# A change to a kernel

A Trainium2 kernel in raw Bass. Each change is traced through the code before it is run; then its result is given, and at the end why.

## The inputs

From the reference program:

~~~python
D_MODEL = 1024
BATCH = 1
SEQ = 256
DEPTH = 2
D_MIX = D_MODEL
ATT_HEADS = 8
ATT_HD = 64
D_ATT = ATT_HEADS * ATT_HD
D_CONV = 256
CONV_GROUPS = 4
CONV_K = 31
D_RNN = 256
RNN_BLOCKS = 4
RNN_BD = D_RNN // RNN_BLOCKS
RNN_CONV_K = 4
RG_C = 8.0
Q_BLOCK = 128
EPS = 1e-6
Q0, Q1 = 0, D_ATT
K0, K1 = Q1, Q1 + D_ATT
V0, V1 = K1, K1 + D_ATT
F0, F1 = V1, V1 + ATT_HEADS
C0, C1 = F1, F1 + 2 * D_CONV
R0, R1 = C1, C1 + D_RNN
G0, G1 = R1, R1 + D_RNN
N_IN = G1
PEER_HEADS = 8
N_KEYS = 128
N_EXPERTS = N_KEYS * N_KEYS
D_KEY = 256
D_HALF = D_KEY // 2
TOPK = 16
TOK_CHUNK = 128
GRID_W = 64
CTX_LEN = 256
N_EVEN = (DEPTH + 1) // 2
N_ODD = DEPTH // 2
MIX_WIDTH = D_MODEL
DA_HEADS = 4
DA_DK = 64
DA_DV = 2 * DA_DK
MLA_HEADS = 4
MLA_NOPE = 128
MLA_ROPE = 64
MLA_V = 128
MLA_Q_LORA = 256
MLA_KV_LORA = 128
EV_IN = 3 * DA_HEADS * 2 * DA_DK + MLA_Q_LORA + MLA_KV_LORA + MLA_ROPE
NA_HEADS = 16
NA_DH = 64
NA_KH = 8
NA_KW = 16
D_FF = -(-8 * D_MODEL // (3 * 256)) * 256
def setup_inputs(seed=0):
    out = dict(first_inputs(seed))
    for name, value in second_inputs(seed + 1).items():
        if name != "x":
            out[name + "_2"] = value
    return out
def setup_inputs(seed=0):
    import zlib
    import numpy as np
    out = dict(_drawn_inputs(seed))
    spreads = {}
    factors = {'norm1_g': 4.226,
     'conv_dw_b': 3.557,
     'conv_ln_g': 5.264,
     'conv_ln_b': 5.631,
     'rg_b_r': 8.0,
     'rg_b_i': 8.0,
     'norm2_g': 4.131,
     'final_g': 5.522,
     'norm_mix_g_2': 3.751,
     'da_q_g_2': 7.094,
     'da_k_g_2': 8.0,
     'da_lq1_2': 64.0,
     'da_lk1_2': 64.0,
     'da_lq2_2': 8.0,
     'da_lk2_2': 8.0,
     'da_out_g_2': 3.143,
     'mla_q_a_g_2': 8.0,
     'mla_kv_a_g_2': 8.0,
     'mla_q_g_2': 8.0,
     'mla_k_g_2': 8.0,
     'mla_kr_g_2': 8.0,
     'na_q_g_2': 8.0,
     'na_k_g_2': 8.0,
     'na_rpb_2': 7.107}
    for name, (base, spread) in spreads.items():
        noise = np.random.default_rng([zlib.crc32(name.encode()), seed]).standard_normal(out[name].shape)
        drawn = base * np.exp(spread * noise) if base else spread * noise
        out[name] = __import__('jax').numpy.asarray(drawn.astype(out[name].dtype))
    for name, factor in factors.items():
        out[name] = (out[name] * factor).astype(out[name].dtype)
    return out
~~~

## The kernel

This version passes the check below. Parts that the changes do not touch are left out, as marked.

~~~python
import math
from contextlib import ExitStack
import numpy as np
import concourse.bass as bass
from concourse import mybir
F32 = mybir.dt.float32
F32R = mybir.dt.float32r
BF16 = mybir.dt.bfloat16
F16 = mybir.dt.float16
U32 = mybir.dt.uint32
ALU = mybir.AluOpType
ACT = mybir.ActivationFunctionType
AXX = mybir.AxisListType.X
P = 128
D = 1024
C = D // P
T = 256
T2 = 2 * T
L = 2
HEADS, HD = 8, 64
# ... lines 21 to 32 left out
FF = 2816
KF = FF // P
# ... lines 35 to 49 left out
NCAND = sum(a * b for _, a, b in RECTS)
SCORE_BANKS = (2, 3, 4, 7)
N_MOD = 48
N_FIN, N_FOUT = 2 * KF, KF
PROJ = [16, 24]
MOD0 = L * N1
SB = [MOD0, MOD0 + PROJ[0] + N_OUT + N_FIN + N_FOUT]
NTILES = SB[1] + PROJ[1] + N_OUT + N_FIN + N_FOUT
MOD_ORDER = (1, 0, 2, 3, 4, 5)
FFN_MODS = [3 if m in (4, 9, 14, 19) else 2 for m in range(KF)]
FFN_ENDS = [next(m for m in range(KF) if sum(FFN_MODS[:m + 1]) >= 8 * (i + 1)) for i in range(6)]
U_POOL = 18
POOL_TILES = [(l * N1 + N_IN + N_OUT, l * N1 + N_IN + N_OUT + N_WQ + U_POOL) for l in range(L)]
CONST = {}
_at = 0
def layer_constants(l):
    return [(f"{n}{l}", w) for n, w in (
# ... lines 67 to 69 left out
EARLY = [("gfin", C), ("cc", 2 * C), ("daq", 1), ("dak", 1), ("lq", 2), ("lk", 2), ("dao", 1),
         ("mqa", 2), ("mkva", 1), ("mqn", 1), ("mqr", 1), ("mk", 1), ("mkr", 1), ("naq", 1), ("nak", 1),
         ("pick", 4), ("ident", P), ("ones", P)] + layer_constants(0)
LATE = layer_constants(1) + [("half", P), ("rot", P), ("mask", P), ("iota", P), ("cos", T), ("sin", T)]
# ... lines 74 to 77 left out
NEARLY = sum(w for _, w in EARLY)
# ... lines 79 to 86 left out
def weight_stream(i):
# ... lines 88 to 98 left out
    for l in range(L):
# ... lines 100 to 108 left out
        f = i["ffn_w_in_2"][l].reshape(D, 2, KF, P).transpose(0, 2, 1, 3).reshape(D, 2 * FF)
        out.append(tiles(f))
        f = i["ffn_w_out_2"][l].reshape(KF // 2, 2, P, 2, 4, P).transpose(3, 0, 2, 1, 4, 5)
        out.append(f.reshape(KF, P, D))
# ... lines 113 to 213 left out
def build(nc, wts, mod_d, cst_d, keys_d, mla_d, bias_d, x_d, ctx_d, out_d, stop_after=None):
    ctx = ExitStack()
    with ctx:
# ... lines 217 to 219 left out
        def S(name):
            if name not in sems:
                sems[name] = ctx.enter_context(nc.semaphore(name))
            return sems[name]
        X = sb("X", [P, C, T2])
# ... lines 225 to 249 left out
        bank = [ctx.enter_context(nc.psum_tensor(f"bank{i}", [P, 512], F32)) for i in range(8)]
        XS = slice(T, T2)
        def k(name, a=0, b=None):
            at, w = CONST[name]
            return K[:, at + a:at + (w if b is None else b)]
# ... lines 255 to 277 left out
        sc = [area(3 * P) for _ in range(2)]
# ... lines 279 to 284 left out
        biasT = area(HEADS, 3 * P)
        Pm = [area(3 * P) for _ in range(2)]
        PT = [arena[:, i * 3 * P:(i + 1) * 3 * P] for i in range(2)]
        cT = area(2, HEADS)
# ... lines 289 to 336 left out
            return mod_sums[0 if g < 6 else 1 + g % 2]
        def mod_slot(n):
            return (mod_in_peer if n < 48 else mod_in_ffn)[n % 2]
        def mod_stage(g):
            return mod_sum(g)[:, 0, 0:2, :].rearrange("p a t -> p (a t)")
        def mod_banks(g):
            return (bank[2], bank[3]) if g < 6 or g == 11 else (bank[6], bank[5])
        mlaw = area(24 * P, at=hi0).rearrange("p (a b) -> p a b", b=P)
        top[0] = hi0 + C * T2 + 7 * C
        AT = [area(4, P) for _ in range(2)]
        sqd = [area(T2) for _ in range(2)]
        rtmp = [sqd[0][:, i * T:(i + 1) * T] for i in range(2)]
# ... lines 349 to 351 left out
        hid, sg = area(KF, T2, at=0), [area(T2) for _ in range(2)]
        Fh, Fl = FR[:, 0], FR[:, 1]
        assert 12288 >= KF * T2 + 2 * T2 and 12288 + 4 * MVF * T2 <= hi0
# ... lines 355 to 394 left out
        def pieces_of(name):
# ... lines 396 to 399 left out
            if name == "a1":
                return [(c, s_) for s_ in (1, 0) for c in range(C)]
            return [(c, s_) for c in range(C) for s_ in (0, 1)]
# ... lines 403 to 436 left out
        def _(pe):
# ... lines 438 to 461 left out
            def norm_spread(name):
                pe.wait_ge(S("norm_ri"), NORMS.index(name) + 1)
                for tb in range(blocks_of(name)):
                    m = mm(spread_bank(name)[:, tb * P:(tb + 1) * P], rr8[:, 2 * tb:2 * tb + 1].broadcast_to([P, P]), ident, True, True)
# ... lines 466 to 471 left out
            def final_spread():
                pe.wait_ge(S("norm_ri"), NORMS.index("fin") + 1)
                for side, b, sem in ((1, 4, "norm_bc"), (0, 5, "fin_bc")):
                    for tb in range(2):
                        a = 2 * tb + side
                        m = mm(bank[b][:, tb * P:(tb + 1) * P], rr8[:, a:a + 1].broadcast_to([P, P]), ident, True, True)
# ... lines 478 to 517 left out
            def mod_fold(g):
                pe.wait_ge(S("mod_mac"), 8 * (g + 1))
                after(pe, S("mod_out"), g)
                for half in range(2):
                    for u in range(4):
                        m = mm(mod_banks(g)[0][32 * u:32 * u + 32, half * T:(half + 1) * T], fold1[:, :],
                               mod_sum(g)[:, u // 2, 2 * (u % 2) + half, :], True, True)
                m.then_inc(S("mod_mm"), 1)
            def mod_turn(g):
                pe.wait_ge(S("mod_ev"), g + 1)
                for i in range(4):
                    m = mm(mod_banks(g)[1][:, 4 * i:4 * i + 4], mod_stage(g)[:, i * P:(i + 1) * P], k("pick"), True, True)
                m.then_inc(S("mod_tp"), 1)
# ... lines 531 to 536 stand in the diff
            Hx = (Hh[:, :, XS], Hl[:, :, XS])
            Hw = (Hh, Hl)
            pe.wait_ge(S("const_in"), 16)
            pe.wait_ge(S("lam_prod"), 1)
            mm(bank[6][:, 0:2], k("ones"), col[:, 60:62], True, True).then_inc(S("lam_mm"), 1)
            for l in range(L):
# ... lines 543 to 546 left out
                for m_ in range(16):
# ... lines 548 to 568 left out
                    if m_ == 12:
# ... lines 570 to 574 left out
                        m.then_inc(S("bc_mm"), 1)
# ... lines 576 to 578 left out
                    value_tile(t0 + 16 + n, n, 2, T, lambda tt: pe.wait_ge(S("proj_ev"), N_EV * l + 13 + tt))
                    if n in (1, 2):
                        gate_spread(l, n + 1)
# ... lines 582 to 591 stand in the diff
                for h in range(HEADS + 2):
                    if h + 1 < HEADS:
                        head_scores(h + 1)
# ... lines 595 to 606 left out
                    if 1 <= h <= HEADS:
# ... lines 608 to 611 left out
                        for i in range(3):
                            m = nc.tensor.transpose(bank[6 + g % 2][:, i * P:(i + 1) * P], Pm[g % 2][:, i * P:(i + 1) * P], ident)
# ... lines 614 to 661 left out
                for pi, (kind, q, qb) in enumerate(PHASES):
                    base = p0 + pi * EQ
                    after(pe, S("mod_out"), 3 * l + sum(p[0:2] in MOD_PEER for p in PHASES[:pi]))
# ... lines 665 to 738 left out
                pe.wait_ge(S("mod_out"), 3 * (l + 1))
# ... lines 740 to 794 left out
            for l in range(L):
# ... lines 796 to 965 left out
                for m_ in range(KF):
                    if m_ >= 2:
                        pe.wait_ge(S("hid"), KF * l + m_ - 1)
# ... lines 969 to 974 left out
                    if l == 0 and m_ - 1 in FFN_ENDS:
                        mod_fold(6 + FFN_ENDS.index(m_ - 1))
                    if l == 0 and m_ - 2 in FFN_ENDS:
                        mod_turn(6 + FFN_ENDS.index(m_ - 2))
                if l == 0:
                    pe.wait_ge(S("mod_out"), 11)
                for half in range(2):
                    for j in range(KF // 2):
                        n = half * (KF // 2) + j
                        w = high(b4 + n)
                        pe.wait_ge(S("mv_lo"), L * NKEY + KF * l + n + 1)
                        if n == 1:
                            pe.wait_ge(S("hid"), KF * (l + 1))
# ... lines 988 to 993 left out
                        for kk in range(2):
                            for m_ in range(4):
                                m = mm(bank[4 * (1 - half) + m_][:, 0:w_], w[:, 4 * kk + m_, :], Fh[:, 2 * (n % MVF) + kk, 0:w_],
                                       False, j == KF // 2 - 1 and kk == 1)
                        m.then_inc(S("tile_done"), 1)
                        if l == 0 and n == 2:
                            mod_fold(11)
                        if l == 0 and n == 4:
                            mod_turn(11)
                        if l == 0 and n == KF // 2 - 1:
                            pe.wait_ge(S("mod_out"), 12)
                        if l == 0 and half and 4 <= j < 8:
                            pe.wait_ge(S("res_ev"), C + 4)
                            norm_sums("a1", j - 4, 1)
        @block.scalar
        def _(act):
# ... lines 1010 to 1012 left out
            def norm_root(name):
# ... lines 1014 to 1016 left out
                if name == "fin":
                    sums, roots = (a.rearrange("p (a b) -> p a b", b=2) for a in (bank[7][:, 0:n], rt8[:, 0:n]))
                    nc.scalar.activation(roots[:, :, 1], sums[:, :, 1], ACT.Sqrt, bias=eps2[:, :], scale=1.0 / D)
                    nc.scalar.activation(roots[:, :, 0], sums[:, :, 0], ACT.Sqrt, bias=eps[:, :], scale=1.0 / D)\
                        .then_inc(S("norm_rt"), 1)
                    return
                nc.scalar.activation(rt8[:, 0:n], sums_bank(name)[:, 0:n], ACT.Sqrt, bias=eps[:, :], scale=1.0 / D)\
# ... lines 1024 to 1032 left out
            def norm_shift(l, name, sh, first=0, end=None):
                for n, (c, s_) in list(enumerate(pieces_of(name)))[first:end]:
                    act.wait_ge(S("h_mul"), MULS[name][0] + n + 1)
                    xs = slice(s_ * T, (s_ + 1) * T)
                    nc.scalar.activation(Hh[:, c, xs], sq2[:, c, xs], ACT.Identity, bias=modv[l][:, sh * C + c, s_:s_ + 1])\
# ... lines 1038 to 1052 left out
            def mod_evac(g):
                act.wait_ge(S("mod_mm"), g + 1)
                nc.scalar.copy(mod_stage(g), mod_banks(g)[0][:, :]).then_inc(S("mod_ev"), 1)
# ... lines 1056 to 1058 left out
            nc.scalar.activation(col[:, 62:64], bank[6][:, 0:2], ACT.Exp).then_inc(S("lam_exp"), 1)
            act.wait_ge(S("x_in"), 16)
            for l in range(L):
# ... lines 1062 to 1070 left out
                def evac(i, out, src, func=ACT.Copy, scale=1.0):
                    act.wait_ge(S("tile_done"), l * N1 + i + 1)
                    nc.scalar.activation(out, src, func, scale=scale).then_inc(S("proj_ev"), 1)
                    hi(l * N1 + i + LEAD)
                act.wait_ge(S("late_in"), 16)
                for i in range(16):
                    b = bank[i % 4][:, 0:T]
                    if i < 2:
                        evac(i, cvA[:, i, :], b)
                        if i == 1:
                            act.wait_ge(S("fz_ready"), l + 1)
                            nc.scalar.activation(fz[1][0:HEADS, :], fz[2][0:HEADS, :], ACT.Exp, scale=-1.0).then_inc(S("fexp"), 1)
                            act.wait_ge(S("lam_abs"), l + 1)
                            nc.scalar.activation(col[:, 2:4], col[:, 0:2], ACT.Exp, scale=-1.0).then_inc(S("lamexp"), 1)
# ... lines 1085 to 1092 left out
                    elif i < 12:
                        evac(i, qT[:, i - 8, :], b, scale=0.125)
                    else:
                        evac(i, kT[:, i - 12, :], b)
                    if i == 13:
                        act.wait_ge(S("loga"), l + 1)
                        nc.scalar.activation(aa[:, :, :], la[:, :, :], ACT.Exp).then_inc(S("rnn_exp"), 1)
                        nc.scalar.activation(th[:, :, :], la[:, :, :], ACT.Tanh, scale=-1.0).then_inc(S("rnn_exp"), 1)
# ... lines 1101 to 1103 left out
                    if i == 11:
                        act.wait_ge(S("rg_mm"), l + 1)
                        for c in range(2):
                            nc.scalar.activation(rg[:, c, :], bank[5][:, c * T:(c + 1) * T], ACT.Sigmoid,
                                                 bias=k(f"br{l}", c, c + 1))
# ... lines 1109 to 1121 stand in the diff
                for h in range(HEADS + 2):
                    if h < HEADS:
                        act.wait_ge(S("att_mx"), HEADS * l + h + 1)
                        if h >= 2:
# ... lines 1126 to 1134 stand in the diff
                        act.wait_ge(S("pt_mm"), HEADS * l + g + 1)
                        if g >= 2:
                            act.wait_ge(S("pv_mm"), HEADS * l + g - 1)
# ... lines 1138 to 1152 left out
                nc.scalar.activation(rt[:, 0:T], bank[0][:, 0:T], ACT.Sqrt, bias=eps[:, :], scale=1.0 / 256)\
# ... lines 1154 to 1157 left out
                for c in range(2):
                    nc.scalar.activation(mixT[:, 4 + c, :], cen[:, c, :], ACT.Silu, bias=k(f"lb{l}", c, c + 1))\
# ... lines 1160 to 1180 left out
                for pi, (kind, q, qb) in enumerate(PHASES):
# ... lines 1182 to 1188 left out
                    def following_high(it, s):
                        if last(it) and s == R - 1 and following[0] == "v":
                            act.wait_ge(S("gm_ev"), N_GATE * l + (following[1] + 1) * GS)
                            for s_ in range(2):
                                h_high(s_, 0, following[1], base + EQ)
                    if kind == "v":
                        def body(it, q=q, base=base):
                            for s in range(R):
# ... lines 1197 to 1201 left out
                                if last(it) and s == 6 and ("v", q) in MOD_PEER:
                                    mod_evac(3 * l + MOD_PEER.index(("v", q)))
                        if l == L - 1 and pi == len(PHASES) - 1:
                            act.wait_ge(S("ctx_in"), 16)
                            for it in range(EQ // R):
                                for s in range(R):
# ... lines 1208 to 1211 left out
                                    if last(it) and s == 0:
                                        mod_evac(5)
# ... lines 1214 to 1256 left out
            def group_root(j, first, count, width):
                act.wait_ge(S("gn_ss"), j + 1)
                b = bank[4 + (j - first) % 4][:, 0:width]
                nc.scalar.activation(b, b, ACT.Sqrt, bias=eps[:, :], scale=1.0 / count).then_inc(S("gn_rt"), 1)
            def token_root(j, count):
                act.wait_ge(S("gn_ss"), G_MLA + j + 1)
                after(act, S("tn_ri"), j - 1)
                nc.scalar.activation(grt8[j % 2], bank[4 + j % 2][:, 0:8], ACT.Sqrt, bias=eps[:, :],
                                     scale=1.0 / count).then_inc(S("gn_rt"), 1)
# ... lines 1266 to 1275 left out
            for l in range(L):
# ... lines 1277 to 1287 left out
                if l == 0:
# ... lines 1289 to 1318 left out
                    for n in range(34):
                        if n < 32:
# ... lines 1321 to 1326 left out
                            for i in range(2 if hh < 4 else 1):
                                m = nc.scalar.activation(Pb[n % 2][:, i, 0:nk], bank[2 * (n % 2) + i][:, 0:nk], ACT.Exp,
                                                         bias=col[:, a0 + i:a0 + i + 1],
# ... lines 1330 to 1344 left out
                        if n == 22:
                            act.wait_ge(S("gn_ss"), G_DA + 4)
                            nc.scalar.activation(grt32, bank[1][:, 0:32], ACT.Sqrt, bias=eps[:, :], scale=1.0 / P)\
# ... lines 1348 to 1353 left out
                else:
# ... lines 1355 to 1371 left out
                    for j in range(19):
                        if j < 16:
                            for n in (32 + 2 * j, 33 + 2 * j):
                                act.wait_ge(S("u_mx"), n + 1)
                                act.wait_ge(S("u_pt"), n - 3)
                                nc.scalar.activation(PN[n % 4], SN[n % 4], ACT.Exp, bias=col[:, 24 + n % 4:25 + n % 4], scale=-1.0,
# ... lines 1378 to 1401 left out
                def hid_high(n):
                    j, b = n % (KF // 2), 2 * (n % MVF)
                    nc.scalar.copy(Fh[:, b:b + 2, 0:w_], hid[:, 2 * j:2 * j + 2, 0:w_]).then_inc(S("mv_hi"), 1)
                for m_ in range(KF):
                    if l == 0 and m_ - 2 in FFN_ENDS:
                        mod_evac(6 + FFN_ENDS.index(m_ - 2))
                    act.wait_ge(S("tile_done"), b3 + 2 * m_ + 1)
                    if m_ >= 2:
                        act.wait_ge(S("hid"), KF * l + m_ - 1)
# ... lines 1411 to 1414 left out
                    if KF - 4 <= m_ < KF - 4 + MVF:
                        hid_high(m_ - KF + 4)
                b4 = b3 + N_FIN
                hi(b4 + LEAD)
                for n in range(KF):
                    act.wait_ge(S("tile_done"), b4 + n + 1)
                    if l == 0 and n == 3:
                        mod_evac(11)
                    if n + MVF < KF:
                        if n == 0:
                            act.wait_ge(S("hid"), KF * (l + 1))
                        hid_high(n + MVF)
                    hi(b4 + n + 1 + LEAD)
                    j = n - KF // 2
# ... lines 1429 to 1434 left out
        def _(dve):
# ... lines 1436 to 1443 left out
            def mod_mac(n):
                g, c = n // 8, n % 8
                w, out = mod_slot(n), mod_sum(g)
                dve.wait_ge(S(f"mod_in{n % 2}"), 16 * (n // 2 + 1))
                if c == 0:
                    after(dve, S("mod_tp"), g if g < 6 else g - 1)
                after(dve, S("mod_mac"), n)
                for j in range(2):
                    by = csil[:, c, j:j + 1]
                    if c == 0:
                        m = v.tensor_scalar(out[:, j], w, by, None, ALU.mult)
                    else:
                        m = v.scalar_tensor_tensor(out=out[:, j], in0=w, scalar=by, in1=out[:, j], op0=ALU.mult, op1=ALU.add)
                m.then_inc(S("mod_mac"), 1)
            def mod_add(g):
                dve.wait_ge(S("mod_tp"), g + 1)
                l, chunk = g // 6, MOD_ORDER[g % 6]
                v.tensor_tensor(modv[l][:, chunk * C:(chunk + 1) * C, :].rearrange("p (q i) j -> p i j q", q=2),
                                mod_banks(g)[1][:, 0:16].rearrange("p (i j q) -> p i j q", i=4, j=2),
                                k(f"mb{l}", chunk * C, (chunk + 1) * C).rearrange("p (q i) -> p i q", q=2).unsqueeze(2)
                                .broadcast_to([P, 4, 2, 2]), ALU.add).then_inc(S("mod_out"), 1)
# ... lines 1465 to 1480 left out
            def make_gains(l):
                dve.wait_ge(S("mod_out"), 12 if l else 5)
                for dst, chunk, gname in ((gA, 1, f"gm{l}"), (gF, 4, f"gf{l}")):
                    seq(v.tensor_scalar(dst, modv[l][:, chunk * C:(chunk + 1) * C, :], 1.0, None, ALU.add))
                    seq(v.tensor_tensor(dst, dst, k(gname).unsqueeze(2).broadcast_to([P, C, 2]), ALU.mult))
            def make_final_weights():
                v.memset(finw[:, :, 0], 1.0)
                seq(v.tensor_tensor(finw[:, :, 1], k("gfin"), k("gfin"), ALU.mult))
                seq(v.tensor_scalar(finw[:, :, 1], finw[:, :, 1], EPS, None, ALU.add))
                seq(v.tensor_tensor(gFA, k("gfin"), gA[:, :, 1], ALU.mult))
            def scale_piece(name, n, gain, r):
                c, s_ = pieces_of(name)[n]
                xs = slice(s_ * T, (s_ + 1) * T)
                v.scalar_tensor_tensor(out=sq2[:, c, xs], in0=X[:, c, xs], scalar=gain(c, s_), in1=r(xs),
                                       op0=ALU.mult, op1=ALU.mult).then_inc(S("h_mul"), 1)
            def low_piece(l, name, n, sh):
                c, s_ = pieces_of(name)[n]
                xs = slice(s_ * T, (s_ + 1) * T)
                dve.wait_ge(S("h_hi"), SPLITS[name][0] + n + 1)
                v.scalar_tensor_tensor(out=Hl[:, c, xs], in0=sq2[:, c, xs], scalar=modv[l][:, sh * C + c, s_:s_ + 1],
                                       in1=Hh[:, c, xs], op0=ALU.add, op1=ALU.subtract).then_inc(S("h_out"), 1)
# ... lines 1502 to 1534 left out
            def log1p(u, s1, s2, acc):
                seq(v.tensor_scalar(s1, u, 2.0, None, ALU.add))
# ... lines 1537 to 1540 left out
                for n in (13, 11, 9, 7, 5, 3):
                    seq(v.scalar_tensor_tensor(out=acc, in0=acc, scalar=1.0 / n, in1=s2, op0=ALU.add, op1=ALU.mult))
                seq(v.scalar_tensor_tensor(out=acc, in0=acc, scalar=1.0, in1=s1, op0=ALU.add, op1=ALU.mult))
# ... lines 1544 to 1553 left out
            for a, name, scale in ((64, "daq", 0.125), (65, "mqn", 192 ** -0.5), (66, "mqr", 192 ** -0.5),
                                   (67, "naq", 0.125), (68, "dao", 1.0 - LAM_INIT)):
                seq(v.tensor_scalar(col[:, a:a + 1], k(name), scale, None, ALU.mult))
            dve.wait_ge(S("lam_exp"), 1)
            seq(v.tensor_tensor(nlam[:, :], col[:, 62:63], col[:, 63:64], ALU.subtract))
            seq(v.tensor_scalar(nlam[:, :], nlam[:, :], LAM_INIT, None, ALU.add))
            for l in range(L):
# ... lines 1561 to 1571 left out
                seq(v.tensor_copy(sel[0:HEADS, :, :], ident[0:HEADS, 0:HEADS].unsqueeze(2).broadcast_to([HEADS, HEADS, P])))
                lo(t0 + 1 + LEAD)
                dve.wait_ge(S("f_mm"), l + 1)
                seq(v.tensor_scalar(z, bank[4][0:HEADS, 0:T], k(f"bf{l}")[0:HEADS, :], None, ALU.add))
# ... lines 1576 to 1580 left out
                seq(v.scalar_tensor_tensor(out=z, in0=fz[5][0:HEADS, :], scalar=-2.0, in1=z, op0=ALU.mult, op1=ALU.add))
                seq(v.memset(fz[3][0:HEADS, :], 1.0))
                seq(v.tensor_tensor_scan(cum[0:HEADS, :], fz[3][0:HEADS, :], z, 0.0, ALU.mult, ALU.add))
# ... lines 1584 to 1588 left out
                seq(v.scalar_tensor_tensor(out=col[:, 18:20], in0=col[:, 16:18], scalar=2.0, in1=col[:, 18:20],
                                           op0=ALU.mult, op1=ALU.add))
# ... lines 1591 to 1596 left out
                def conv(out, src, taps, w, b, span, last):
                    for j in span:
                        for c in range(2):
                            if j == 0:
                                last[c] = link(v.tensor_scalar(out[:, c, :], src[:, c, 0:T], w[:, c * taps:c * taps + 1],
                                                               b[:, c:c + 1], ALU.mult, ALU.add))
                            else:
                                dve.wait_ge(S("dve_order"), last[c])
                                last[c] = link(v.scalar_tensor_tensor(
                                    out=out[:, c, :], in0=src[:, c, j:j + T], scalar=w[:, c * taps + j:c * taps + j + 1],
                                    in1=out[:, c, :], op0=ALU.mult, op1=ALU.add))
                ends = [0, 0]
                conv(xr, rpad, RTAPS, k(f"rw{l}"), k(f"rb{l}"), range(RTAPS), ends)
                dve.wait_ge(S("dve_order"), ends[1])
                dve.nop().then_inc(S("xr_ready"), 1)
                def taps(a, b):
# ... lines 1613 to 1624 stand in the diff
                    taps(2 + 2 * i, 4 + 2 * i)
                dve.wait_ge(S("rg_ev"), 2 * l + 2)
# ... lines 1627 to 1631 left out
                dve.wait_ge(S("bc_mm"), 5 * l + 1)
                v.tensor_copy(cT[:, :, :], bank[5][:, 0:2 * HEADS].rearrange("p (a b) -> p a b", a=2)).then_inc(S("bc_ev"), 1)
# ... lines 1634 to 1637 left out
                v.scalar_tensor_tensor(out=m2[:, :, :], in0=m2[:, :, :], scalar=1.0, in1=th[:, :, :],
                                       op0=ALU.add, op1=ALU.mult).then_inc(S("m2_ready"), 1)
# ... lines 1640 to 1647 left out
                for c in range(2):
                    n = link(v.tensor_tensor_scan(hs[:, c, :], aa[:, c, :], bx[:, c, :], 0.0, ALU.mult, ALU.add))
                dve.wait_ge(S("dve_order"), n)
                v.tensor_tensor(mixT[:, 6:8, :], hs[:, :, :], gateG[:, :, :], ALU.mult).then_inc(S("rnn_out"), 1)
                lo(t0 + N_IN - 2 + LEAD)
                gate_bias(2)
# ... lines 1654 to 1659 stand in the diff
                    v.tensor_tensor(Hl[:, cs[0]:cs[-1] + 1, XS], mixT[:, cs[0]:cs[-1] + 1, :], Hh[:, cs[0]:cs[-1] + 1, XS],
                                    ALU.subtract).then_inc(S("h_out"), 1)
                for h in range(HEADS + 1):
                    if h < HEADS:
                        dve.wait_ge(S("att_mm"), HEADS * l + h + 1)
# ... lines 1665 to 1678 stand in the diff
                        sm = col[:, 12 + 2 * (g % 2):14 + 2 * (g % 2)]
                        seq(v.reciprocal(sm, sm))
                        v.tensor_scalar(Pm[g % 2][:, 0:P], Pm[g % 2][:, 0:P], sm[:, 0:1], None, ALU.mult)
                        v.tensor_scalar(Pm[g % 2][:, P:], Pm[g % 2][:, P:], sm[:, 1:2], None, ALU.mult)\
# ... lines 1683 to 1687 left out
                        if g == HEADS - 1:
                            dve.wait_ge(S("ln_sum"), l + 1)
                            for c in range(2):
                                m = v.scalar_tensor_tensor(out=cen[:, c, :], in0=bank[0][:, 0:T], scalar=-1.0 / 256,
                                                           in1=yconv[:, c, :], op0=ALU.mult, op1=ALU.add)
# ... lines 1693 to 1704 left out
                for m_ in range(N_OUT):
                    lo(t0 + N_IN + m_ + LEAD)
                    dve.wait_ge(S("tile_done"), l * N1 + N_IN + m_ + 1)
                    v.tensor_tensor(X[:, m_, XS], X[:, m_, XS], bank[m_ % 4][:, 0:T], ALU.add).then_inc(S("op_ev"), 1)
                norm_split(f"n2.{l}", X[:, :, XS], k(f"g2_{l}"))
                def top16(vals, idx, src, scratch):
                    seq(v.max(vals[:, 0:8], src))
                    v.max_index(idx[:, 0:8], vals[:, 0:8], src)
                    seq(v.match_replace(scratch, vals[:, 0:8], src, -3.0e38))
# ... lines 1714 to 1729 left out
                for i0, ni, nj in RECTS:
                    n = link(v.tensor_tensor(cand[:, :, at:at + ni * nj].rearrange("p l (i j) -> p l i j", i=ni),
                                             first[:, :, i0:i0 + ni].unsqueeze(3).broadcast_to([P, 16, ni, nj]),
                                             second[:, :, 0:nj].unsqueeze(2).broadcast_to([P, 16, ni, nj]), ALU.add))
# ... lines 1734 to 1740 left out
                seq(v.tensor_copy(ssf.unsqueeze(2), svf[:, :, 0:1]))
                v.tensor_tensor(svf, svf, ssf.unsqueeze(2).broadcast_to([P, 16, 16]), ALU.subtract).then_inc(S("sv_sub"), 1)
                lo_next[0] = p0 + U_POOL
                beside()
                v.tensor_copy(iota16, k("iota", 0, 16).unsqueeze(2).broadcast_to([P, 16, 2]))
# ... lines 1746 to 1754 left out
                seq(below(shifts[:, 0, :], shifts[:, 1, :], -2.0, shifts[:, 0, :], ALU.add, ALU.max))
                seq(below(shifts[:, 0, :], shifts[:, 2, :], -8.0, shifts[:, 0, :], ALU.add, ALU.max))
                seq(below(row, place, -56.0, shifts[:, 0, :], ALU.add, ALU.max))
                beside()
                for n, width in enumerate((16.0, 8.0, 4.0)):
                    below(shifts[:, n, :], row, -width, place, ALU.mult, ALU.add)
                seq(below(place, row, -1.0, place, ALU.mult, ALU.add))
                beside()
                seq(below(shifts[:, 0, :], shifts[:, 1, :], -16.0, shifts[:, 0, :], ALU.add, ALU.max))
                seq(below(shifts[:, 0, :], shifts[:, 2, :], -32.0, shifts[:, 0, :], ALU.add, ALU.max))
# ... lines 1765 to 1791 left out
                v.tensor_tensor(g4, g4, ssum.unsqueeze(3).broadcast_to([P, 2, 8, 16]), ALU.mult).then_inc(S("gate_ready"), 1)
# ... lines 1793 to 1800 left out
                v.tensor_copy(iotar, k("iota").unsqueeze(2).broadcast_to([P, P, 2])).then_inc(S("iota_half"), 1)
# ... lines 1802 to 1909 left out
                for i in range(4):
                    dve.wait_ge(S("acc_tp"), 4 * l + i + 1)
                    v.scalar_tensor_tensor(out=X[:, 2 * i:2 * i + 2, XS], in0=bank[i][:, :].rearrange("p (a b) -> p a b", a=2),
                                           scalar=1.0 / GATE_SCALE, in1=X[:, 2 * i:2 * i + 2, XS],
                                           op0=ALU.mult, op1=ALU.add).then_inc(S("peer_out"), 1)
# ... lines 1915 to 1938 left out
            def rope(r_):
# ... lines 1940 to 1944 left out
                v.tensor_tensor(t_[:, XS], rtmp[0], rtmp[1], ALU.add).then_inc(S("rope_out"), 1)
# ... lines 1946 to 1952 left out
            def residual(l, m_, b, gate, count):
                for s_ in ((0, 1) if l == 0 else (1,)):
                    xs = slice(s_ * T, (s_ + 1) * T)
                    src = bank[b][:, xs] if l == 0 else bank[b][:, 0:T]
# ... lines 1957 to 1959 left out
            for l in range(L):
# ... lines 1961 to 1968 left out
                if l == 0:
# ... lines 1970 to 1990 left out
                    for n in range(33):
                        if n < 32:
# ... lines 1993 to 1996 left out
                            for i in range(2 if hh < 4 else 1):
                                m = v.tensor_reduce(col[:, a0 + i:a0 + i + 1], bank[2 * (n % 2) + i][:, 0:nk], AXX, ALU.max,
                                                    negate=True)
# ... lines 2000 to 2025 left out
                else:
# ... lines 2027 to 2032 left out
                    for j in range(18):
# ... lines 2034 to 2039 left out
                        if j < 16:
                            for n in (32 + 2 * j, 33 + 2 * j):
                                h = na_head(n)
                                dve.wait_ge(S("u_mm"), n + 1)
                                dve.wait_ge(S(f"bias{h % NB}"), 16 * (h // NB + 1))
                                dve.wait_ge(S("u_exp"), n - 3)
                                v.tensor_tensor_reduce(SN[n % 4], bank[n % 4][:, :], nab[h % NB][:, na_rows(n), :], -1.0, 3.0e38,
                                                       ALU.add, ALU.min, col[:, 24 + n % 4:25 + n % 4]).then_inc(S("u_mx"), 1)
# ... lines 2048 to 2057 left out
                def hid_low(n):
                    j, b = n % (KF // 2), 2 * (n % MVF)
                    dve.wait_ge(S("mv_hi"), L * NKEY + KF * l + n + 1)
                    v.tensor_tensor(Fl[:, b:b + 2, 0:w_], hid[:, 2 * j:2 * j + 2, 0:w_], Fh[:, b:b + 2, 0:w_], ALU.subtract)\
                        .then_inc(S("mv_lo"), 1)
                for m_ in range(KF):
                    lo(b3 + 2 * m_ + 1 + LEAD)
                    dve.wait_ge(S("tile_done"), b3 + 2 * m_ + 2)
                    dve.wait_ge(S("silu"), KF * l + m_ + 1)
                    v.tensor_tensor(hid[:, m_, 0:w_], sg[m_ % 2][:, 0:w_], bank[2 * (m_ % 2) + 1][:, 0:w_], ALU.mult)\
                        .then_inc(S("hid"), 1)
                    if KF - 4 <= m_ < KF - 4 + MVF:
                        hid_low(m_ - KF + 4)
                    if l == 0:
                        for n in range(sum(FFN_MODS[:m_]), sum(FFN_MODS[:m_ + 1])):
                            mod_mac(48 + n)
                        if m_ - 3 in FFN_ENDS:
                            mod_add(6 + FFN_ENDS.index(m_ - 3))
                for n in range(KF):
                    lo(b4 + n + LEAD)
                    if n + MVF < KF:
                        hid_low(n + MVF)
                    if l == 0 and n == 5:
                        mod_add(11)
                    if n == KF // 2:
                        if l == 0:
                            dve.wait_ge(S("mod_out"), 6)
                        for m_ in range(4):
                            dve.wait_ge(S("tile_done"), b4 + KF // 2)
                            residual(l, m_, 4 + m_, 5, m_)
                dve.wait_ge(S("tile_done"), b4 + KF)
# ... lines 2089 to 2092 left out
        def _(pool):
# ... lines 2094 to 2104 left out
            def mod_loads(a, b):
                for n in range(a, b):
                    after(pool, S("mod_mac"), n - 1)
# ... lines 2108 to 2120 left out
            for n, w in enumerate((4, 2, 1)):
                after(pool, S("ctx_sum"), n)
                nc.gpsimd.tensor_tensor(sq2[:, 0:w, 0:T], sq2[:, 0:w, 0:T], sq2[:, w:2 * w, 0:T], ALU.add).then_inc(S("ctx_sum"), 1)
# ... lines 2124 to 2130 left out
            for h in range(16):
                if h >= NB:
                    pool.wait_ge(S("u_mx"), 32 + 4 * (h // 2 - 1))
                pool.dma_start(nab[h % NB][:, :, T:], bias_d[h].rearrange("p (a b) -> p a b", a=2)).then_inc(S(f"bias{h % NB}"), 16)
def kernel(**inputs):
# ... lines 2136 to 2138 left out
    arrays = {
        "weights": weight_stream(i), "mods": mod_stream(i), "constants": constants(i), "keys": key_blocks(i), "mla": mla_blocks(i),
        "bias": na_bias(i), "x": np.ascontiguousarray(i["x"][0].T), "context": np.ascontiguousarray(i["ctx_2"][0].T),
# ... lines 2142 to 2145 left out
    build(nc, aps["weights"], aps["mods"], aps["constants"], aps["keys"], aps["mla"], aps["bias"], aps["x"], aps["context"], out)
    r = _run(nc, [arrays], core_ids=[0])
    return np.ascontiguousarray(r.results[0]["out"].T)[None]
~~~

## The check

Each version is built for the chip and then run in the instruction-level simulator with its race detector on. The run must end, and the outputs must be finite and agree with the reference within bounds. A version can fail by a data race, a semaphore race, a deadlock, NaN or inf, wrong values, a read of memory that it has not written, or a refusal by the build. The simulator fills memory that was never written with NaN and refuses most reads of bytes that still belong to an earlier tile. The race detector takes semaphore waits and drains, with what follows from them, as order. Queue order serves between TensorE's matmuls and transposes, except in the row-tile case below; on another engine it does not order a compute instruction's write after an earlier compute instruction's read, whatever the distance. It also counts as data races, when nothing orders them, two engines on one PSUM bank and 32-partition quadrant, reads included; two matmuls from different row tiles of one tiling mode into one bank and quadrant; and two Pool instructions in which different Q7 cores both read or both write the same 16 partitions, the cores being counted from each operand's start partition. A wait on an engine's compute instruction covers its earlier compute instructions. Most reads of SBUF or PSUM bytes last written under another tensor's name are refused, padding included.

## Change 1, to the kernel above

~~~diff
--- before.py
+++ after.py
@@ -531,6 +531,8 @@
             def gate_spread(l, i):
                 if i:
                     pe.wait_ge(S("bc_ev"), 5 * l + i)
+                if i >= 2:
+                    pe.wait_ge(S("bc_mid"), 4 * l + i - 1)
                 for h in (2 * i, 2 * i + 1):
                     m = mm(bank[6 - i % 2][:, (h % 2) * T:(h % 2 + 1) * T], sel[0:HEADS, h, :], ncum[0:HEADS, :], True, True)
                 m.then_inc(S("bc_mm"), 1)
@@ -582,10 +584,11 @@
                 keep_clock(4, bank[2])
                 pe.wait_ge(S("proj_ev"), N_EV * (l + 1))
                 pe.wait_ge(S("bc_ev"), 5 * (l + 1))
+                pe.wait_ge(S("bc_mid"), 4 * (l + 1))
                 def head_scores(h):
                     po, hc, b = slice(64 * (h % 2), 64 * (h % 2) + 64), h // 2, bank[4 + h % 2]
                     if h >= 2:
-                        pe.wait_ge(S("att_sc"), HEADS * l + h - 1)
+                        pe.wait_ge(S("att_mx"), HEADS * l + h - 1)
                     mm(b[:, 0:P], qT[po, hc, 0:P], kT[po, hc, 0:P], True, True)
                     mm(b[:, P:3 * P], qT[po, hc, P:T], kT[po, hc, :], True, True).then_inc(S("att_mm"), 1)
                 head_scores(0)
@@ -1109,13 +1112,24 @@
                             m = nc.scalar.activation(ig[:, c, :], bank[6][:, c * T:(c + 1) * T], ACT.Sigmoid,
                                                      bias=k(f"bi{l}", c, c + 1))
                             m.then_inc(S("rg_ev"), 1)
+                def gate_middle(i):
+                    act.wait_ge(S("bc_ev"), 5 * l + 1)
+                    act.wait_ge(S("bc_mm"), 5 * l + i + 2)
+                    for h in (2 * i, 2 * i + 1):
+                        m = nc.scalar.activation(biasT[:, h, P:2 * P], bank[6 - i % 2][:, (h % 2) * T:(h % 2) * T + P],
+                                                 ACT.Identity, bias=cT[:, 1, h:h + 1])
+                    m.then_inc(S("bc_mid"), 1)
                 for n in range(4):
+                    if n < 2:
+                        gate_middle(n)
                     if n < 3:
                         act.wait_ge(S("tile_done"), l * N1 + 16 + n + 1)
                     else:
                         for tt in range(2):
                             value_evac(l, vtok[:, tt, :], tt, 2, l * N1 + 19, "proj_ev")
                     hi(l * N1 + 16 + n + LEAD)
+                    if n >= 2:
+                        gate_middle(n)
                 def mix_high(p):
                     cs = MIX_PARTS[p]
                     nc.scalar.copy(Hh[:, cs[0]:cs[-1] + 1, XS], mixT[:, cs[0]:cs[-1] + 1, :]).then_inc(S("h_hi"), 1)
@@ -1126,9 +1140,9 @@
                             act.wait_ge(S("pt_mm"), HEADS * l + h - 1)
                         nm = col[:, 8 + 2 * (h % 2):10 + 2 * (h % 2)]
                         sm = col[:, 12 + 2 * (h % 2):14 + 2 * (h % 2)]
-                        nc.scalar.activation(Pm[h % 2][:, 0:P], sc[h % 2][:, 0:P], ACT.Exp, bias=nm[:, 0:1],
+                        nc.scalar.activation(Pm[h % 2][:, 0:P], sc[h % 2][:, 0:P], ACT.Exp, bias=nm[:, 0:1], scale=-1.0,
                                              accum_out=sm[:, 0:1])
-                        nc.scalar.activation(Pm[h % 2][:, P:], sc[h % 2][:, P:], ACT.Exp, bias=nm[:, 1:2],
+                        nc.scalar.activation(Pm[h % 2][:, P:], sc[h % 2][:, P:], ACT.Exp, bias=nm[:, 1:2], scale=-1.0,
                                              accum_out=sm[:, 1:2]).then_inc(S("att_exp"), 1)
                     if 1 <= h <= HEADS:
                         g = h - 1
@@ -1613,12 +1627,13 @@
                     conv(yconv, ypad, TAPS, k(f"cw{l}"), k(f"cb{l}"), range(a, min(b, TAPS)), ends)
                 def gate_bias(i):
                     dve.wait_ge(S("bc_mm"), 5 * l + i + 2)
-                    src = bank[6 - i % 2][:, :].rearrange("p (a b) -> p a b", a=2)
-                    mk = k("mask").unsqueeze(1).broadcast_to([P, 2, P])
-                    dst = biasT[:, 2 * i:2 * i + 2, :]
-                    v.tensor_tensor(dst[:, :, 0:P], src[:, :, 0:P], mk, ALU.add)
-                    v.tensor_copy(dst[:, :, P:2 * P], src[:, :, 0:P])
-                    v.tensor_tensor(dst[:, :, 2 * P:], src[:, :, P:], mk, ALU.add).then_inc(S("bc_ev"), 1)
+                    dve.wait_ge(S("bc_ev"), 5 * l + 1)
+                    for h in (2 * i, 2 * i + 1):
+                        src = bank[6 - i % 2][:, (h % 2) * T:(h % 2 + 1) * T]
+                        for a in range(2):
+                            m = v.scalar_tensor_tensor(out=biasT[:, h, 2 * a * P:(2 * a + 1) * P], in0=src[:, a * P:(a + 1) * P],
+                                                       scalar=cT[:, a, h:h + 1], in1=k("mask"), op0=ALU.add, op1=ALU.add)
+                    m.then_inc(S("bc_ev"), 1)
                 taps(0, 2)
                 for i in range(6):
                     lo(lo_next[0])
@@ -1654,6 +1669,7 @@
                 lo(t0 + N_IN - 1 + LEAD)
                 gate_bias(3)
                 dve.wait_ge(S("bc_ev"), 5 * (l + 1))
+                dve.wait_ge(S("bc_mid"), 4 * (l + 1))
                 def mix_low(p):
                     cs = MIX_PARTS[p]
                     dve.wait_ge(S("h_hi"), SPLITS[f"m{l}"][0] + p + 1)
@@ -1665,14 +1681,10 @@
                         if h >= 2:
                             dve.wait_ge(S("att_exp"), HEADS * l + h - 1)
                         s_, b = sc[h % 2], bank[4 + h % 2]
-                        v.scalar_tensor_tensor(out=s_[:, 0:P], in0=b[:, 0:P], scalar=cT[:, 0, h:h + 1],
-                                               in1=biasT[:, h, 0:P], op0=ALU.add, op1=ALU.add)
-                        v.scalar_tensor_tensor(out=s_[:, P:], in0=b[:, P:3 * P], scalar=cT[:, 1, h:h + 1],
-                                               in1=biasT[:, h, P:], op0=ALU.add, op1=ALU.add).then_inc(S("att_sc"), 1)
-                        dve.wait_ge(S("att_sc"), HEADS * l + h + 1)
                         nm = col[:, 8 + 2 * (h % 2):10 + 2 * (h % 2)]
-                        v.tensor_reduce(nm[:, 0:1], s_[:, 0:P], AXX, ALU.max, negate=True)
-                        v.tensor_reduce(nm[:, 1:2], s_[:, P:], AXX, ALU.max, negate=True).then_inc(S("att_mx"), 1)
+                        v.tensor_tensor_reduce(s_[:, 0:P], b[:, 0:P], biasT[:, h, 0:P], -1.0, 3.0e38, ALU.add, ALU.min, nm[:, 0:1])
+                        v.tensor_tensor_reduce(s_[:, P:], b[:, P:3 * P], biasT[:, h, P:], -1.0, 3.0e38, ALU.add, ALU.min,
+                                               nm[:, 1:2]).then_inc(S("att_mx"), 1)
                     if h >= 1:
                         g = h - 1
                         dve.wait_ge(S("att_exp"), HEADS * l + g + 1)
~~~

### Trace

1. The hunks in order.
- PE `gate_spread`: for `i >= 2` adds a wait on the new semaphore `bc_mid` at `4*l + i - 1` before writing `bank[6 - i % 2]`.
- PE before `head_scores`: adds `bc_mid >= 4*(l+1)`; the wait for `h >= 2` moves from `att_sc` to `att_mx`.
- ACT: new `gate_middle(i)` reads `bank[6 - i % 2]` and `cT[:, 1, h]`, writes `biasT[:, h, P:2*P]`, increments `bc_mid`; called for n = 0, 1 before the tile wait and n = 2, 3 after `hi`.
- ACT softmax: both `Exp` get `scale=-1.0`.
- DVE `gate_bias`: adds `bc_ev >= 5*l + 1`; four `scalar_tensor_tensor` read the bank, `cT`, `mask`, and write blocks 0 and 2 of `biasT`; the `tensor_copy` is gone.
- DVE after `gate_bias(3)`: adds `bc_mid >= 4*(l+1)`.
- DVE scores: `att_sc` and two reduces give way to two `tensor_tensor_reduce` writing `sc` and `nm`.

2. Semaphore counts per layer. `bc_mm` gets five increments: one at `m_ == 12` and one per `gate_spread`. `bc_ev` gets five: the `cT` copy after `dve.wait_ge(S("bc_mm"), 5 * l + 1)`, then one per `gate_bias`. So `bc_ev = 5l+1` means `cT` is written and `5l+i+2` means `gate_bias(i)` is complete, provided the copy is issued first. The new wait at the head of `gate_bias` needs that too; the call sites of `gate_bias(0)` and `(1)` are left out. `bc_mid` gets four per layer, all from ACT: 1 to 4 in layer 0, 5 to 8 in layer 1, matching `4*(l+1)`.

3. Who reads the spread banks, and when? `gate_spread(l, i)` writes all 128 partitions of `bank[6 - i % 2]`, columns 0:256 and 256:512, and raises `bc_mm` to `5l+i+2`. Two readers now wait on that value:
- DVE: `dve.wait_ge(S("bc_mm"), 5 * l + i + 2)` and `bc_ev >= 5*l + 1`, then reads `bank[6 - i % 2][:, (h % 2) * T:(h % 2 + 1) * T]`.
- ACT: `act.wait_ge(S("bc_ev"), 5 * l + 1)` and `bc_mm >= 5*l + i + 2`, then reads `bank[6 - i % 2][:, (h % 2) * T:(h % 2) * T + P]`.

For l = 0: i = 0 is bank 6 with `bc_mm >= 2`, i = 1 bank 5 with 3, i = 2 bank 6 with 4, i = 3 bank 5 with 5. The ACT wait on `bc_ev` is 1 for every i, which is the `cT` copy only; completion of `gate_bias(i)` would be `bc_ev >= i + 2`. DVE waits on `bc_mid` only after `gate_bias(3)`. No direct edge joins the two readers.

4. Does an indirect chain order them? Take i = 3, bank 5. PE calls `gate_spread(l, 3)` at value tile n = 2, after `bc_ev >= 3` and `bc_mid >= 2`. Both readers start only after that matmul's `bc_mm = 5`.
- DVE before ACT: `gate_bias(3)` raises `bc_ev` to 5. PE waits for that value only after the value loop, past `pe.wait_ge(S("proj_ev"), N_EV * (l + 1))`. `gate_middle(3)` follows `value_evac` of tile 19 and `hi(...)`. Tile 19 is issued on PE before the `bc_ev >= 5` wait, so its completion carries no news of `gate_bias(3)`. On DVE, `lo(t0 + N_IN - 1 + LEAD)` stands before `gate_bias(3)`, so any signal from it does not cover the bank reads either.
- - **ACT before DVE:** the only increment that covers `gate_middle(3)` before the head loop is `bc_mid = 4`, and DVE waits for it only after `gate_bias(3)`. An increment made by `value_evac` or `hi` earlier in the ACT queue does not cover reads issued later.

For i = 2, bank 6: `gate_bias(2)` follows `lo(t0 + N_IN - 2 + LEAD)`, and `gate_middle(2)` follows `hi(l*N1 + 18 + LEAD)`. Even if that `lo` waits on that `hi`, the ACT reads come after it in the queue and stay uncovered. The bodies of `hi`, `lo` and `value_evac` are left out. On the printed lines, ScalarE and VectorE read one bank on all four quadrants with no order. The Trainium skill, "PSUM — Partial Sum Buffer", states that two engines on one bank and quadrant collide, a read against a read included, whether or not the columns overlap. The check counts this as a data race.

5. Overwrites by PE. `gate_spread(0, 2)` rewrites bank 6: `bc_mid >= 1` covers `gate_middle(0)`. The unchanged `bc_ev >= 5l + i` is 2, which covers `gate_bias(0)`. `gate_spread(0, 3)` rewrites bank 5 after `bc_mid >= 2` and `bc_ev >= 3`, both readers of i = 1. `head_scores(1)` writes bank 5 and the transposes write bank 6 after `bc_ev >= 5` and `bc_mid >= 4`. These write-after-read pairs are closed.

6. Can the new waits form a cycle? ACT runs `gate_middle(0)` before waiting for tile 16, and `gate_middle(1)` before waiting for tile 17. They need `bc_mm` 2 and 3, from spreads 0 and 1, which carry no `bc_mid` wait. Spread 2 at n = 1 needs `bc_mid >= 1`, given at ACT n = 0. Spread 3 at n = 2 needs `bc_mid >= 2`, given at ACT n = 1 after tile 16 only. `gate_middle(2)` and `(3)` need spreads already issued by then. The call sites of spreads 0 and 1 are left out; among the printed waits no cycle appears.

7. `biasT` and `cT`. DVE writes columns 0:128 and 256:384 per head, ACT writes 128:256; the three blocks are disjoint and cover all 384 for h = 0 to 7. DVE reads them after `bc_ev >= 5(l+1)` and `bc_mid >= 4(l+1)`. Both readers of `cT` wait on `bc_ev >= 5l+1`. For layer 1, PE's waits for `bc_ev >= 5(l+1)` and `bc_mid >= 4(l+1)` put all layer 0 reads of `cT` ahead of the next `bc_mm`, and so ahead of the next copy.

8. The removed `att_sc`. PE waited on it before reusing `bank[4 + h % 2]`. Now `att_mx >= 8l + h - 1` is raised by the second fused instruction of head h-2, the last reader of that bank: h = 2 waits for 1, h = 7 for 6. The DVE self-wait guarded a reread of `sc` that no longer exists. `att_exp >= 8l + h - 1` still guards `sc` and `nm`.

9. Values. Old score: `b + cT[:,0] + src + mask` for block 0, `b + cT[:,1] + src` for the middle, `b + cT[:,1] + src[P:] + mask` for the last. The new `biasT` holds the same terms: a = 0 gives block 0, a = 1 gives columns 256:384 from `src[:, P:2P]`. The fused call has the argument pattern of the `SN` call, paired there with `Exp` at `scale=-1.0`. Read that way, `sc = -(b + bias)`, `nm = min(sc) = -max`, and `exp(-sc + nm) = exp(score - max)`, the earlier quantity up to rounding order.

10. Legality. Each new DVE instruction takes one PSUM tensor input; the others and the pointer scalars are fp32 SBUF from partition 0. The ACT bias is a `[128, 1]` SBUF pointer. One semaphore is added and `att_sc` drops out; the total cannot be formed.

11. Weighing. Counts, overwrites, values and operands close. The reads of banks 6 and 5 by `gate_middle` and `gate_bias` have no ordering edge, and that gap holds on every schedule since it lies in the waits themselves. It is met in layer 0, before any attention result. A deadlock through an unprinted call site is a lesser possibility. The forecast is a PSUM bank conflict reported as a data race.

Verdict before the run: it fails with a data race (chance of passing: 5 in 100).

### Result

The version failed with a data race.

~~~text
PsumBankConflict: PSUM bank conflict (core 0): DVE READ(bank6) and the earlier Activation READ(bank6) both use PSUM bank 6, partitions 0-31, and nothing orders them: the earlier instruction is Activation instruction #59 and engine DVE is only synchronized with Activation instructions through #54.
Prior Instruction I-17439 : ACT Activation out=[dt.float32@arena_set+21504:[[24976, 128], [1, 128]]] in=[dt.float32@bank6_set+256:[[512, 128], [1, 128]], dt.float32@arena_set+24841:[[24976, 128], [1, 1]], 1, 0] func=ActivationFunctionType.Identity  update:S[bc_mid]++1
Current Instruction I-23390 : DVE TensorScalarPtr wait:S[bc_ev]>=1 out=[dt.float32@arena_set+20992:[[24976, 128], [1, 128]]] in=[dt.float32@bank6_set:[[512, 128], [1, 128]], dt.float32@arena_set+24832:[[24976, 128], [1, 1]], dt.float32@K_set+2038:[[2806, 128], [1, 128]]] op0=AluOpType.add reverse0=False op1=AluOpType.add reverse1=False apply_transpose=False is_tensor_scalar_addr=False is_scalar_tensor_tensor=True is_tensor_tensor_scan=False negate_second_output=False 
~~~

## Trying a fix

Step 3 of the trace found this: `gate_middle` and `gate_bias` share only `bc_mm` and the `cT` wait, the printed `bc_ev>=1`. The scalar addresses 24841 and 24832 fit `cT[:, 1, 1]` and `cT[:, 0, 0]`, so i = 0. DVE must await `bc_mid` for every i.

~~~diff
--- before.py
+++ after.py
@@ -1629,4 +1629,5 @@
                     dve.wait_ge(S("bc_mm"), 5 * l + i + 2)
                     dve.wait_ge(S("bc_ev"), 5 * l + 1)
+                    dve.wait_ge(S("bc_mid"), 4 * l + i + 1)
                     for h in (2 * i, 2 * i + 1):
                         src = bank[6 - i % 2][:, (h % 2) * T:(h % 2 + 1) * T]
~~~

Each `gate_bias(i)` now starts after the last ACT read of its bank, in both layers; PE already waits for both readers. The new risk is a cycle: `gate_middle(1)` needs value tile 16, whose weights DVE must likely have split before `gate_bias(1)`. The ACT read came first for i = 0, and `gate_middle(2)` and `(3)` need no later `gate_bias`. Left-out call sites and the untested fused scores keep some doubt. Chance of passing: 83 in 100.

The patched version passed the check.

The run confirms that the added wait orders both readers and closes no cycle, and that the fused scores agree within bounds; the patched version was not run on a chip. The patch cures the fault. It gives up overlap between `gate_bias(i)` and `gate_middle(i)`, and keeps the split. The reverse order, with ACT's `bc_ev` wait raised to `5 * l + i + 2`, would also order the pair. Whether it closes a cycle rests on left-out lines: the calls of `gate_bias(0)` and `gate_bias(1)` and the body of `lo`. The weight-split worry in the forecast guessed at left-out lines.

## Why change 1 failed

The check's rule decides: two engines on one PSUM bank and quadrant are a race, reads included, unless waits order one after the other, directly or through a chain. Before the change, DVE alone read these spread results.

On a chip the fault can show too if the reads overlap in time (not run): the Trainium skill, "PSUM — Partial Sum Buffer", reports status 1004 and mostly wrong data for overlapping ScalarE and VectorE reads, disjoint columns included.

The trace in hindsight. Steps 3 and 4 decided it, and both hold. Step 4 tested indirect chains for `i = 3` and `i = 2` only; the reported pair is `i = 0`, covered by step 3's general statement. Steps 2, 4 and 6 rested on left-out call sites and the bodies of `hi`, `lo` and `value_evac`. Step 9 inferred the `tensor_tensor_reduce` arguments from the `SN` call. The patched version keeps the fused lines and the PE waits, so its pass settles the value doubt within the check's bounds and the cycle doubt for the waits as patched.

To carry over. When a change moves part of a PSUM evacuation to a second engine, check that one reader is ordered after the other's completion for that bank and quadrant, by a direct wait or through a chain of waits. A shared wait on the producing matmul orders neither against the other, and disjoint columns do not help.
